# A change to a kernel

A Trainium2 kernel in raw Bass. Each change is traced through the code before it is run; then its result is given, and at the end why.

## The inputs

From the reference program:

~~~python
D_MODEL = 1024
BATCH = 1
SEQ = 256
DEPTH = 1
DEC_BATCH = 1
DEC_SEQ = 2048
PAST_LEN = 256
GRID_W = 64
MIX_GLA = 512
MIX_CONV = 512
GLA_HEADS = 4
GLA_DK = 64
GLA_DV = MIX_GLA // GLA_HEADS
GLA_KEY = GLA_HEADS * GLA_DK
GATE_RANK = 16
GATE_TAU = 16.0
CHUNK = 64
CONV_W = 31
N_EXPERTS = 16
EC_FACTOR = 2
D_EXPERT = 1024
EPS = 1e-6
IN_COLS = 2 * GLA_KEY + 2 * MIX_GLA + 2 * GATE_RANK + 2 * MIX_CONV
kernel_name = 'hymba_gla_conformer_ec_diffusion_step'
_drawn_inputs = setup_inputs
def setup_inputs(seed: int = 0) -> dict:
    key = jax.random.key(seed)
    ks = jax.random.split(key, 28)
    def nrm(k, shape, s):
        return jax.random.normal(k, shape, jnp.float32) * s
    st_shape = (DEC_BATCH, DEPTH, GLA_HEADS, GLA_DK, GLA_DV)
    return {
        'x_prompt': nrm(ks[0], (BATCH, SEQ, D_MODEL), 1.0),
        'x_sample': nrm(ks[1], (DEC_BATCH, DEC_SEQ, D_MODEL), 1.0),
        'state_gla_fwd': nrm(ks[2], st_shape, 1.0),
        'state_gla_bwd': nrm(ks[3], st_shape, 1.0),
        'c': nrm(ks[4], (DEC_BATCH, D_MODEL), 1.0),
        'c_ctx': nrm(ks[5], (D_MODEL,), 1.0),
        'norm_mix_g': 1.0 + nrm(ks[6], (DEPTH, D_MODEL), 0.05),
        'norm_ffn_g': 1.0 + nrm(ks[7], (DEPTH, D_MODEL), 0.05),
        'norm_final_g': 1.0 + nrm(ks[8], (D_MODEL,), 0.05),
        'w_mod': nrm(ks[9], (DEPTH, D_MODEL, 6 * D_MODEL), 0.5 * D_MODEL ** -0.5),
        'b_mod': nrm(ks[10], (DEPTH, 6 * D_MODEL), 0.01),
        'w_in': nrm(ks[11], (DEPTH, D_MODEL, IN_COLS), D_MODEL ** -0.5),
        'w_decay_f': nrm(ks[12], (DEPTH, GATE_RANK, GLA_KEY), GATE_RANK ** -0.5),
        'b_decay_f': nrm(ks[13], (DEPTH, GLA_KEY), 0.1),
        'w_decay_b': nrm(ks[14], (DEPTH, GATE_RANK, GLA_KEY), GATE_RANK ** -0.5),
        'b_decay_b': nrm(ks[15], (DEPTH, GLA_KEY), 0.1),
        'gla_norm_g': 1.0 + nrm(ks[16], (DEPTH, GLA_DV), 0.05),
        'conv_w': nrm(ks[17], (DEPTH, CONV_W, MIX_CONV), CONV_W ** -0.5),
        'conv_b': nrm(ks[18], (DEPTH, MIX_CONV), 0.01),
        'conv_ln_g': 1.0 + nrm(ks[19], (DEPTH, MIX_CONV), 0.05),
        'conv_ln_b': nrm(ks[20], (DEPTH, MIX_CONV), 0.01),
        'w_out': nrm(ks[21], (DEPTH, MIX_GLA + MIX_CONV, D_MODEL), (MIX_GLA + MIX_CONV) ** -0.5),
        'w_router': nrm(ks[22], (DEPTH, D_MODEL, N_EXPERTS), D_MODEL ** -0.5),
        'w_e_gate': nrm(ks[23], (DEPTH, N_EXPERTS, D_MODEL, D_EXPERT), D_MODEL ** -0.5),
        'w_e_up': nrm(ks[24], (DEPTH, N_EXPERTS, D_MODEL, D_EXPERT), D_MODEL ** -0.5),
        'w_e_down': nrm(ks[25], (DEPTH, N_EXPERTS, D_EXPERT, D_MODEL), D_EXPERT ** -0.5),
    }
def setup_inputs(seed=0):
    import zlib
    import numpy as np
    out = dict(_drawn_inputs(seed))
    spreads = {}
    factors = {'state_gla_fwd': 8.0,
     'state_gla_bwd': 8.0,
     'norm_ffn_g': 4.396,
     'gla_norm_g': 5.885,
     'conv_b': 8.0,
     'conv_ln_g': 6.408,
     'conv_ln_b': 8.0}
    for name, (base, spread) in spreads.items():
        noise = np.random.default_rng([zlib.crc32(name.encode()), seed]).standard_normal(out[name].shape)
        drawn = base * np.exp(spread * noise) if base else spread * noise
        out[name] = __import__('jax').numpy.asarray(drawn.astype(out[name].dtype))
    for name, factor in factors.items():
        out[name] = (out[name] * factor).astype(out[name].dtype)
    return out
~~~

## The kernel

This version passes the check below. Parts that the changes do not touch are left out, as marked.

~~~python
import concourse.bass as bass
from concourse import mybir
from contextlib import ExitStack
D = 1024
KC = D // 128
TP, TL = 256, 2048
NTOK = TP + TL
NTILE = NTOK // 128
BT = 512
NBLK = TL // BT
H, DK, DV, CH = 4, 64, 128, 64
RANK = 16
CW = 31
# ... lines 14 to 32 left out
class Sig:
    def __init__(self, sem, p, l=None, base=0):
        self.sem, self.p, self.l, self.base = sem, p, p if l is None else l, base
    def again(self, p, l=None):
        return Sig(self.sem, p, l, self.base + self.p + NBLK * self.l)
# ... lines 38 to 40 left out
class Blk:
# ... lines 42 to 49 left out
    def at(self, sig, j):
        return sig.base + j if self.prompt else self.i * sig.l + (sig.base + sig.p + j)
# ... lines 52 to 59 left out
def hybrid_layer(nc, x_prompt, x_sample, state_gla_fwd, state_gla_bwd, c, c_ctx, norm_mix_g, norm_ffn_g,
# ... lines 61 to 63 left out
    f32, f32r, bf16, u32 = mybir.dt.float32, mybir.dt.float32r, mybir.dt.bfloat16, mybir.dt.uint32
# ... lines 65 to 67 left out
    AX = mybir.AxisListType
    ctx = ExitStack()
    with ctx:
# ... lines 71 to 88 left out
        keep = sb("keep", [128, 2, 128], u32)
# ... lines 90 to 104 left out
        ids = sb("ids", [128, NE, 3], u32)
        ids_g, ids_s = sb("ids_g", [128, 3], u32), sb("ids_s", [128, 3], u32)
# ... lines 107 to 122 left out
        with ExitStack() as st:
            wo_hl = group(st, "wo_hl", [128, 2, KC, D], f32r)
            cat_hl = group(st, "cat_hl", [128, 2, KC, BT], f32r)
            work3 = group(st, "work_out", [128, WORK3])
        with ExitStack() as st:
            raw5, hl5, act_hl5 = weights_group(st, "exp")
            work5 = group(st, "work_exp", [128, WORK])
        psum = [ctx.enter_context(nc.psum_tensor(f"bank{i}", [128, 512], f32)) for i in range(8)]
        h_hl = act_hl[:, 0:2 * KC * BT].rearrange("p (s k t) -> p s k t", s=2, k=KC)
        xe_hl = act_hl5[:, 0:2 * KC * CAP].rearrange("p (s k t) -> p s k t", s=2, k=KC)
        he_hl = act_hl5[:, 2 * KC * CAP:4 * KC * CAP].rearrange("p (s k t) -> p s k t", s=2, k=KC)
        W2 = carve(work, WORK, [("x", 4 * D), ("A", H * BT), ("B", H * BT), ("C", H * BT), ("q", H * BT), ("k", H * BT),
                    ("u", 4 * BT), ("kT", 512), ("pf", 512), ("pb", 512), ("pp", 512), ("oi", 2 * 512),
                    ("S", 9 * 512), ("acc", 4 * BT), ("r", 2 * BT), ("cl", H * BT // CH)])
        W2["v"], W2["z"] = W2["k"], W2["kT"]
        vecs, w_cv = W2["A"][0:112, 0:128], W2["A"][0:CW, 128:640]
        wz = W2["A"][:, 640:640 + KC * 2 * RANK].rearrange("p (k c) -> p k c", k=KC)
        x_t = W2["x"].rearrange("p (b d) -> p b d", b=4)
        m_row = W2["B"][0:2, :]
        v_t = W2["v"].rearrange("p (t c) -> p t c", t=4)
        oi_t = W2["oi"].rearrange("p (b h t) -> p b h t", b=2, h=H)
        S_t = W2["S"].rearrange("p (n c) -> p n c", n=9)
        W3 = carve(work3, WORK3, [("q", H * BT), ("cat", KC * BT), ("r", H * BT), ("S", 9 * 512), ("sq", 4 * BT),
                                  ("rs", BT), ("x", 2 * D), ("xn", 2 * D), ("h2", 2 * KC * 128), ("gt1", 2 * D),
                                  ("wrA", 2 * KC * NE), ("brow", 2 * NE), ("selc", 25)])
        S3 = W3["S"].rearrange("p (n c) -> p n c", n=9)
        x3 = W3["x"].rearrange("p (b d) -> p b d", b=2)
        xn3 = W3["xn"].rearrange("p (b d) -> p b d", b=2)
        h2T = W3["h2"].rearrange("p (b k t) -> p b k t", b=2, k=KC)
        gt1 = W3["gt1"].rearrange("p (c d) -> p c d", c=2)
        wrA = W3["wrA"].rearrange("p (c k e) -> p c k e", c=2, k=KC)
        brow = W3["brow"].rearrange("p (c e) -> p c e", c=2)
        selc = W3["selc"].rearrange("p (h c) -> p h c", h=5)
        diag = W3["sq"].rearrange("p (j c) -> p j c", j=16)
        wstage = [W3[n].rearrange("p (k c) -> p k c", k=2) for n in ("x", "xn", "h2")]
        def part(name, m, h):
            return W3[name][:, h * BT:h * BT + T3[m]]
        def cat_f(m):
            return W3["cat"].rearrange("p (k t) -> p k t", k=KC)[:, :, 0:T3[m]]
        m_t = work[:, 8192:8192 + MOD1 * KC * 512].rearrange("p (n k c) -> p n k c", n=MOD1, k=KC)
# ... lines 163 to 170 stand in the diff
        KT = carve(work5[:, WORK - TAIL:WORK], TAIL, [("same", 64), ("below", 64), ("e8", 8), ("a8", 8), ("et", 16),
                                                      ("ia", 8), ("ib", 8), ("ip", CAPP // 2), ("lat", NL), ("pr", 2)])
        same_e, below_e = (KT[n].bitcast(bf16).rearrange("p (g e) -> p g e", e=NE) for n in ("same", "below"))
        own_e8, own_a8, own_et, lat_id = KT["e8"], KT["a8"], KT["et"], KT["lat"]
        iota_a, iota_b, iota_p = (KT[n].bitcast(f16) for n in ("ia", "ib", "ip"))
        pr_id = KT["pr"].bitcast(f16).rearrange("p (t c) -> p t c", c=2)
        N_CONST = 45
        SEG = ((0, 128), (128, 256), (256, 384))
        cnt_b = W4["cnt"].bitcast(bf16)
        A4, B4, Bt4 = (W4[n].bitcast(f16).rearrange("p (t e a) -> p t e a", e=NE, a=16) for n in ("A", "B", "Bt"))
        ohp = W4["ohp"].bitcast(f16).rearrange("p (t e s) -> p t e s", t=2, e=NE)
        W5 = carve(work5, WORK, [("raw2", 2 * KC * 256), ("xg", 3 * (D + NE)), ("h32", 2 * CAP), ("sg", 2 * CAP),
                    ("hx", 2 * CAP), ("yT", 4 * CAP), ("y", 3 * D), ("gate", 4)])
        xg = W5["xg"].rearrange("p (t d) -> p t d", t=3)
        h32e = W5["h32"].rearrange("p (b t) -> p b t", b=2)
        sg_t = W5["sg"].rearrange("p (b t) -> p b t", b=2)
        hx_t = W5["hx"].rearrange("p (b t) -> p b t", b=2)
        yT_t = W5["yT"].rearrange("p (b t) -> p b t", b=4)
        y_t = W5["y"].rearrange("p (t d) -> p t d", t=3)
        raw2 = W5["raw2"].rearrange("p (s k c) -> p s k c", s=2, k=KC)
        gate_t = W5["gate"]
        stat6 = logits.rearrange("p t e -> p (t e)")
        W6 = carve(work5, WORK, [("x", NTILE * D), ("g", D), ("junk", 2 * D)])
        x6 = W6["x"].rearrange("p (b d) -> p b d", b=NTILE)
        FIN = (0, 2, 6, 12, NTILE)
        V_C, V_CTX, V_GM, V_GF, V_BM, V_CB, V_LG, V_LB, V_GN, V_BD = 0, 8, 16, 24, 32, 80, 84, 88, 92, 93
        NV = 97
        s_alone = sem("s_alone")
        s_vec = sem("s_vec")
        s_cst = sem("s_cst")
        s_vconst = sem("s_vconst")
        s_vT, s_col = sem("s_vT"), sem("s_col")
        s_silc = sem("s_silc")
        s_wz = sem("s_wz")
        s_m1 = [sem(f"s_m1_{j}") for j in range(MOD1)]
        s_mu, s_mr = sig("s_mu", MOD1 + 1, MODB + 1), sig("s_mr", MOD1, MODB // 2)
        s_modv = sig("s_modv", 1)
        s_raw = [sem("s_raw0"), sem("s_raw1")]
        s_wst = [sem("s_wst0"), sem("s_wst1")]
        s_w = [[sig(f"s_w{i}{q}", 0, 16 * (NPROJ // 2)) for q in range(2)] for i in range(2)]
# ... lines 211 to 220 left out
        s_g, s_cum = sig("s_g", 1), sig("s_cum", 2)
        s_cl = sig("s_cl", 3)
        s_D = sig("s_D", 1)
        s_ex = sig("s_ex", 3)
        s_kfb, s_qfb = sig("s_kfb", 2), sig("s_qfb", 2)
        s_dk = sig("s_dk", 3)
        s_sg, s_u, s_conv = sig("s_sg", 4), sig("s_u", 4), sig("s_conv", TAPS)
        s_v, s_r = sig("s_v", 2, 4), sig("s_r", 4)
        s_kt, s_kte = sig("s_kt", 2, 4), sig("s_kte", 2, 4)
        s_sf, s_sb = sig("s_sf", 2, 4), sig("s_sb", 2, 4)
        s_pf, s_pb, s_pp = sig("s_pf", 2, 4), sig("s_pb", 2, 4), sig("s_pp", 2, 4)
        s_upd, s_ue, s_fs = sig("s_upd", 4, 8), sig("s_ue", 4, 8), sig("s_fs", 4, 8)
        s_c0, s_c1 = sig("s_c0", 1), sig("s_c1", 1)
        s_oi, s_oe = sig("s_oi", 2, 4), sig("s_oe", 2, 4)
        s_qst, s_sst, s_cstr = sig("s_qst", 16), sig("s_sst", 32, 16), sig("s_cstr", 16)
        s_ost = [sig("s_ost0", 16, 32), sig("s_ost1", 16, 32)]
        s_rst = [sig("s_rst0", 32), sig("s_rst1", 32)]
        s_st = sem("s_st")
        r_qS, r_o, r_r, r_c = sem("r_qS"), sem("r_o"), sem("r_r"), sem("r_c")
        r_wh, r_wl = sem("r_wh"), sem("r_wl")
        r_sel, r_dg, r_gt, r_gr = sem("r_sel"), sem("r_dg"), sem("r_gt"), sem("r_gr")
        r_wr, r_br = sem("r_wr"), sem("r_br")
        r_c0, r_bs, r_c1, r_nst = sem("r_c0"), sem("r_bs"), sem("r_c1"), sem("r_nst")
        r_in, r_o1, r_sq, r_me, r_xc, r_csq = (sem("r_in"), sem("r_o1"), sem("r_sq"), sem("r_me"), sem("r_xc"),
                                               sem("r_csq"))
        r_st, r_sr, r_rc, r_bc = sem("r_st"), sem("r_sr"), sem("r_rc"), sem("r_bc")
        r_or, r_on, r_cn, r_si = sem("r_or"), sem("r_on"), sem("r_cn"), sem("r_si")
        r_y, r_x2, r_ev, r_ro, r_lg = sem("r_y"), sem("r_x2"), sem("r_ev"), sem("r_ro"), sem("r_lg")
        r_T, r_hi, r_lo = s_uh.again(0), s_hhi.again(0), s_hlo.again(0)
        r_wo = [Sig(s_m1[i], 0, 0, 16) for i in range(3)]
        r_x = [s_xin[0].again(16, 32), s_xin[1].again(16, 32)]
        r_s2, r_r2, r_i2, r_xn, r_xT = (s_sq.again(2, 4), s_rt.again(2, 4), s_rstd.again(2, 4), s_xn.again(2, 4),
                                        s_xT.again(2, 4))
        r_x2st, r_h2st = [sem("r_x2st0"), sem("r_x2st1")], [sem("r_h2st0"), sem("r_h2st1")]
        def upto(eng, sig_, n):
            eng.wait_ge(sig_.sem, sig_.base + n)
        def piece(m, t, half):
            i = 2 * half + t if NT3[m] == 2 else (3 * half + t if t < 3 else 6 + half)
            return 2 * G3[m] + i + 1
        k_v, k_e, k_af, k_c = sem("k_v"), sem("k_e"), sem("k_af"), sem("k_c")
        k_m, k_cnt = sem("k_m"), sem("k_cnt")
# ... lines 262 to 268 stand in the diff
        e_si, e_h, e_hhi, e_hlo = sem("e_si"), sem("e_h"), sem("e_hhi"), sem("e_hlo")
        e_yT, e_yt, e_yev, e_sc = sem("e_yT"), sem("e_yt"), sem("e_yev"), sem("e_sc")
        e_u = sem("e_u")
        def halves_done(e, j, q):
            return 2 * NEXP * e + (2 * j + q + 1)
        f_x, f_sq, f_rt, f_rc, f_y, f_st = ([sem(f"f_x{i}") for i in range(len(FIN) - 1)], r_s2.again(NTILE),
                                                 r_r2.again(NTILE), r_i2.again(NTILE), sem("f_y"),
                                                 sem("f_st"))
        def stage_end(eng, n):
            eng.drain().then_inc(s_ph, 1)
            eng.wait_ge(s_ph, 5 * n)
        block = ctx.enter_context(nc.Block())
        w_in_v = w_in[0].rearrange("(k p) c -> p k c", p=128)
        w_out_v = w_out[0].rearrange("(k p) c -> p k c", p=128)
        w_mod_v = w_mod[0].rearrange("(k p) c -> p k c", p=128)
        def slot(base, j):
            return (base + j) % 2
        def turn(base, per, i, j):
            return (base + j) // 2 + (per // 2) * i if not isinstance(i, int) or i else (base + j) // 2
        def wait_pos(eng, s, v):
            if isinstance(v, int) and v <= 0:
                return
            eng.wait_ge(s, v)
        @block.sync
        def _(sp):
            for r, n, a in ((V_C, 8, c[0]), (V_CTX, 8, c_ctx), (V_GM, 8, norm_mix_g[0]), (V_GF, 8, norm_ffn_g[0]),
                            (V_BM, 48, b_mod[0]), (V_CB, 4, conv_b[0]), (V_LG, 4, conv_ln_g[0]),
                            (V_LB, 4, conv_ln_b[0]), (V_GN, 1, gla_norm_g[0])):
                sp.dma_start(vecs[r:r + n, :], a.rearrange("(a b) -> a b", b=128)).then_inc(s_vec, 16)
            for a, o in ((b_decay_f, 0), (b_decay_b, 64)):
                sp.dma_start(vecs[V_BD:V_BD + 4, o:o + 64], a[0].rearrange("(h k) -> h k", h=H)).then_inc(s_vec, 16)
            sp.dma_start(w_cv[:, :], conv_w[0]).then_inc(s_vec, 16)
            sp.dma_start(wr[:, :, :], w_router[0].rearrange("(k p) e -> p k e", p=128)).then_inc(s_vec, 16)
            sp.dma_start(wz[:, :, :], w_in_v[:, :, OZ:OZ + 2 * RANK]).then_inc(s_vec, 16)
            sp.wait_ge(s_cst, 3)
            for a, r, o in ((w_decay_f, 0, 0), (w_decay_b, RANK, 64)):
                sp.dma_start(wdec[r:r + RANK, :].rearrange("r (h c) -> r h c", h=H)[:, :, o:o + 64],
                             a[0].rearrange("r (h k) -> r h k", h=H)).then_inc(s_vec, 16)
            for t in range(2):
                sp.dma_start(x_t[:, t, :], x_prompt[0][128 * t:128 * t + 128, :]).then_inc(s_xin[t].sem, 16)
            for j in range(MOD1):
# ... lines 310 to 487 left out
        def _(act):
# ... lines 489 to 506 left out
            def x_square(b, pb):
# ... lines 508 to 510 left out
                for t in range(b.NT):
                    b.wait(act, s_xin[t], 16)
                    b.wait(act, s_sq, t)
                    act.activation(W2["r"], x_t[:, t, :], ACT.Square, accum_out=stat[:, t:t + 1]).then_inc(s_sq.sem, 1)
# ... lines 515 to 535 left out
            def stage2(b, nb):
                n = 0 if b.prompt else b.i + 1
                T = b.T
# ... lines 539 to 566 left out
                act.activation(W2["A"][:, 0:H * T], W2["A"][:, 0:H * T], ACT.Exp, scale=1.0 / TAU).then_inc(s_ex.sem, 1)
# ... lines 568 to 616 left out
            def mod_row(b, q):
                b.wait(act, s_mu, 2 * q + 2)
                act.activation(W2["A"][0:2, 512 * q:512 * q + 512], psum[2 + q][0:2, :], ACT.Copy).then_inc(s_mr.sem, 1)
# ... lines 620 to 704 left out
            def token(g):
                act.wait_ge(r_x2, g + 1)
                act.activation(xn3[:, g % 2, :], x3[:, g % 2, :], ACT.Square, accum_out=stat[:, g % 4:g % 4 + 1])\
# ... lines 708 to 836 left out
            for t in range(NTILE):
                act.wait_ge(f_x[sum(t >= z for z in FIN[1:])], 32 if t < FIN[1] else 16)
                if t >= 2:
                    act.wait_ge(f_sq.sem, f_sq.base + t - 1)
                act.activation(W6["junk"][:, D * (t % 2):D * (t % 2) + D], x6[:, t, :], ACT.Square,
                               accum_out=stat6[:, t:t + 1]).then_inc(f_sq.sem, 1)
                act.wait_ge(f_sq.sem, f_sq.base + t + 1)
# ... lines 844 to 846 left out
        def _(pool):
            made = [0]
            def step():
# ... lines 850 to 852 left out
            step()
            pool.memset(ones[:, :], 1.0).then_inc(s_cst, 1)
            step()
            pool.memset(wdec[:, :], 0.0).then_inc(s_cst, 1)
            step()
            pool.memset(reset[:, :], 1.0).then_inc(s_cst, 1)
            step()
            pool.affine_select(out=ident[:, :], in_=ident[:, :], compare_op=ALU.not_equal, fill=1.0, base=0,
                               pattern=[[-1, 128]], channel_multiplier=1).then_inc(s_cst, 1)
            step()
            pool.memset(reset[0:64, :].rearrange("p (n t) -> p n t", t=CH)[:, :, 0:1], 0.0).then_inc(s_cst, 1)
            step()
            pool.memset(reset[64:128, :].rearrange("p (n t) -> p n t", t=CH)[:, :, CH - 1:CH], 0.0).then_inc(s_cst, 1)
            step()
            kf, kb = W2["r"][:, 0:128], W2["r"][:, BT:BT + 128]
            for m in (kf, kb):
                pool.memset(m, 1.0).then_inc(s_cst, 1)
                step()
            for m, cm, st in ((kf, -1, 1), (kb, 1, -1)):
                pool.affine_select(out=m, in_=m, compare_op=ALU.is_ge, fill=0.0, base=0,
                                   pattern=[[st, 128]], channel_multiplier=cm).then_inc(s_cst, 1)
                step()
            for m in (kf, kb):
                pool.memset(m[0:64, 64:128], 0.0).then_inc(s_cst, 1)
                step()
                pool.memset(m[64:128, 0:64], 0.0).then_inc(s_cst, 1)
                step()
            pool.tensor_copy(keep[:, 0, :], kf).then_inc(s_cst, 1)
            step()
            pool.tensor_copy(keep[:, 1, :], kb).then_inc(s_cst, 1)
            step()
            pool.memset(eps[:, :], EPS).then_inc(s_cst, 1)
            step()
# ... lines 886 to 933 left out
            def routing_constants():
                def chain(ins):
                    n_c[0] += 1
                    ins.then_inc(k_c, 1)
# ... lines 938 to 941 left out
                for g in range(8):
                    chain(pool.affine_select(out=same_e[:, :, :], in_=same_e[:, :, :], compare_op=ALU.not_equal,
                                             fill=1.0, base=-NE * g, pattern=[[0, 8], [-1, NE]], channel_multiplier=1))
                for g in range(7):
                    chain(pool.affine_select(out=below_e[:, g + 1:8, :], in_=below_e[:, g + 1:8, :],
                                             compare_op=ALU.not_equal, fill=1.0, base=-NE * g,
                                             pattern=[[0, 7 - g], [-1, NE]], channel_multiplier=1))
                for own, n in ((own_e8, 16), (own_et, 8)):
                    cols = 128 // n
                    chain(pool.memset(own[:, :], 1.0))
                    chain(pool.affine_select(out=own[:, :], in_=own[:, :], compare_op=ALU.is_ge, fill=0.0, base=0,
                                             pattern=[[-n, cols]], channel_multiplier=1))
                    chain(pool.affine_select(out=own[:, :], in_=own[:, :], compare_op=ALU.is_ge, fill=0.0, base=n - 1,
                                             pattern=[[n, cols]], channel_multiplier=-1))
                chain(pool.memset(own_a8[:, :], 0.0))
                for g in range(16):
                    chain(pool.affine_select(out=own_a8[:, :], in_=own_a8[:, :], compare_op=ALU.not_equal, fill=1.0,
                                             base=-8 * g, pattern=[[-1, 8]], channel_multiplier=1))
                for out, pattern, cm in ((iota_a[:, :], [[16, 16]], 0), (iota_b[:, :], [[1, 16]], 0),
                                         (iota_p[:, :], [[1, CAPP]], 0), (lat_id[:, :], [[128, NL]], 1),
                                         (pr_id[:, :, :], [[128, 2], [0, 2]], 1)):
                    chain(pool.iota(out, pattern, base=0, channel_multiplier=cm, allow_small_or_imprecise_dtypes=True))
# ... lines 964 to 984 left out
            def expert(e, last):
# ... lines 986 to 996 left out
                for t, n in ((0, 128), (1, 128), (2, CAPP)):
                    pool.indirect_dma_start(x2_rows[:, :], bass.IndirectOffsetOnAxis(ap=ids_s[0:n, t:t + 1], axis=0),
                                            y_t[0:n, t, :], None, compute_op=ALU.add).then_inc(e_sc, 16)
# ... lines 1000 to 1012 left out
        def _(pe):
# ... lines 1014 to 1021 left out
            def three(out, lh, ll, rh, rl, first, last_):
# ... lines 1023 to 1025 left out
            def proj_half(b, j, q):
# ... lines 1027 to 1031 left out
                for k in range(KC):
                    w = hl[:, s, q, :, k, :]
                    last = three(psum[2 * (j % 2) + q][:, 0:b.T], w[:, 0], w[:, 1], h_hl[:, 0, k, 0:b.T],
                                 h_hl[:, 1, k, 0:b.T], k == 0, k == KC - 1)
                last.then_inc(s_uh.sem, 1)
            def value_half(b, j, q):
# ... lines 1038 to 1043 left out
                for t in (2 * q, 2 * q + 1):
                    for k in range(KC):
                        a = h_hl[:, :, k, 128 * t:128 * t + 128]
                        last = three(psum[2 * (j % 2) + q][:, 256 * (t % 2):256 * (t % 2) + 256], a[:, 0], a[:, 1],
# ... lines 1048 to 1060 left out
            def stage2(b, nb):
                T = b.T
                b.wait(pe, s_pb, 0)
                b.wait(pe, s_hlo, b.NT)
                for k in range(KC):
                    last = three(psum[6][0:2 * RANK, 0:T], wz_hl[:, 0, k, :], wz_hl[:, 1, k, :], h_hl[:, 0, k, 0:T],
# ... lines 1067 to 1134 left out
            def mod_back(b):
                wait_alone(pe, s_alone, s_mr.sem, b.at(s_mr, MODB // 2))
                for j in range(2 * MODB):
                    last = pe.transpose(psum[2][:, 2 * j:2 * j + 2], W2["A"][0:2, 128 * j:128 * j + 128],
                                        ident[0:2, 0:2])
                last.then_inc(s_mu.sem, 1)
            def scores(b, t):
                T = b.T
# ... lines 1143 to 1147 left out
                for h in range(H):
                    last = pe.transpose(psum[4][:, 128 * h:128 * h + 128],
                                        W2["A"][:, h * T + 128 * t:h * T + 128 * t + 128], ident[:, :])
# ... lines 1151 to 1176 left out
            def inter(m):
                T = T3[m]
# ... lines 1179 to 1207 left out
            def spread(m):
                pe.wait_ge(r_rc, m + 1)
                for h in range(5):
# ... lines 1211 to 1216 left out
                    pe.matmul(psum[6 + h % 2][:, 0:T3[m]], ident[0:5, h:h + 1].broadcast_to([5, 128]), W3["rs"][0:5, 0:T3[m]], start=True,
                              stop=True).then_inc(r_bc, 1)
            def out_half(g, q):
# ... lines 1220 to 1228 left out
                for k in range(KC):
# ... lines 1230 to 1232 left out
                    last = three(psum[2 * (g % 2) + q][:, :], a[:, 0], a[:, 1], wo_hl[:, 0, k, 512 * q:512 * q + 512],
# ... lines 1234 to 1251 left out
            def prologue():
# ... lines 1253 to 1258 left out
                for c in range(2):
                    for k in range(KC):
                        last = pe.matmul(psum[5][:, NE * c:NE * c + NE],
                                         mod[:, 24 + k, c:c + 1].broadcast_to([128, 128]), wr[:, k, :],
# ... lines 1263 to 1290 left out
                out_half(g0 + 2, 0)
                row_T(g0 + 1)
                if prep:
                    spread(prep)
                out_half(g0 + 2, 1)
                router(g0 + 1)
                out_half(g0 + 3, 0)
                row_T(g0 + 2)
                out_half(g0 + 3, 1)
                router(g0 + 2)
            p, first, final = Blk(), Blk(0), Blk(NBLK - 1)
            pe.wait_ge(s_col, 2)
            x_T(p, None, 0)
            x_T(p, None, 1)
            pe.wait_ge(s_silc, 1)
            for j in range(MOD1):
                pe.wait_ge(s_m1[j], 16)
                for k in range(KC):
                    last = pe.matmul(psum[4 + j][0:2, :], scond[:, :, k], m_t[:, j, k, :], start=(k == 0),
                                     stop=(k == KC - 1))
                last.then_inc(s_mu.sem, 1)
            pe.wait_ge(s_mr.sem, MOD1)
            for j in range(4 * MOD1):
                last = pe.transpose(psum[7][:, 2 * j:2 * j + 2], m_row[:, 128 * j:128 * j + 128], ident[0:2, 0:2])
            last.then_inc(s_mu.sem, 1)
            pe.wait_ge(s_wz, 2)
            stage2(p, first)
            for i in range(NBLK - 1):
                stage2(Blk(i), Blk(i + 1))
            stage2(final, None)
            stage_end(pe, 1)
            prologue()
            for m in range(NBLK + 1):
                stage3(m)
            row_T(NTILE - 1)
            router(NTILE - 1)
            stage_end(pe, 2)
            same, below = (m[:, :, :].rearrange("p g e -> p (g e)") for m in (same_e, below_e))
            pe.wait_ge(k_v, 5)
            for g in range(2):
                pe.transpose(psum[0][:, 128 * g:128 * g + 128], W4["aff"][:, 2 * NE + 128 * g:2 * NE + 128 * g + 128],
# ... lines 1332 to 1347 stand in the diff
              .then_inc(k_T, 1)
            pe.wait_ge(k_tab, TAB_P)
            for e in range(NE):
                for t in range(2):
                    last = pe.matmul(psum[5][0:CAPP, 2 * e:2 * e + 2], ohp[:, t, e, :], pr_id[:, t, :], start=(t == 0),
                                     stop=(t == 1))
            last.then_inc(k_cnt, 1)
            for t in range(NL):
                pe.wait_ge(k_bt, t + 1)
                for g in range(2):
                    last = pe.matmul(psum[3 + g][:, 0:128], A4[:, t, 8 * g:8 * g + 8].rearrange("p e a -> p (e a)"),
                                     Bt4[:, t, 8 * g:8 * g + 8].rearrange("p e b -> p (e b)"), start=(t == 0),
                                     stop=(t == NL - 1))
            last.then_inc(k_cnt, 1)
            for g in range(2):
                pe.wait_ge(k_tab, TAB_Z + g + 1)
                pe.matmul(psum[6 * g][:, 0:16], W4["Z"][:, 128 * g:128 * g + 128], own_et[:, :], start=True,
                          stop=True).then_inc(k_cnt, 1)
            def gather_T(e, k):
                if k == 0:
                    pe.wait_ge(e_gat, 48 * e + 48)
                wait_pos(pe, e_xh, 8 * e + max(k - 1, 0))
                for t in range(3):
                    last = pe.transpose(psum[4 + k % 2][:, 128 * t:128 * t + 128], xg[:, t, 128 * k:128 * k + 128],
                                        ident[:, :])
                last.then_inc(e_xk, 1)
            def out_T(e, d):
                pe.wait_ge(e_yT, 8 * e + (d + 1))
                wait_pos(pe, e_yev, 8 * e + max(d - 1, 0))
                for t, n in ((0, 128), (1, 128), (2, CAPP)):
                    last = pe.transpose(psum[6 + d % 2][0:n, 128 * t:128 * t + 128],
                                        yT_t[:, d % 4, 128 * t:128 * t + n], ident[:, :])
                last.then_inc(e_yt, 1)
            def expert(e, before, last_e):
                for j in range(NEXP):
                    s = j % 2
                    if j < 8:
                        rhs, bank = xe_hl, (0 if j % 2 == 0 else 2)
                    else:
                        rhs, bank = he_hl, 2 * (j % 2)
                    for q in range(2):
# ... lines 1389 to 1400 left out
                        for k in range(KC):
# ... lines 1402 to 1406 left out
                            last = three(psum[bank + q][:, 0:CAP], w[:, 0], w[:, 1], rhs[:, 0, k, :], rhs[:, 1, k, :],
# ... lines 1408 to 1428 left out
        def _(dve):
# ... lines 1430 to 1436 left out
            def mod_tiles(b, t0, cnt):
                b.wait(dve, s_mu, MOD1 + 1 if b.prompt else MODB + 1)
                bias = col[:, bass.ds(V_BM + t0, cnt)].unsqueeze(2).broadcast_to([128, cnt, 2])
                dve.tensor_tensor(mod[:, bass.ds(t0, cnt), :],
                                  psum[7 if b.prompt else 2][:, 0:2 * cnt].rearrange("p (t c) -> p t c", c=2),
                                  bias, ALU.add).then_inc(s_modv.sem, 1)
            def norm_scale(n, m0, g, A):
                dve.tensor_scalar(A[:, :, :], mod[:, m0:m0 + 8, :], 1.0, None, ALU.add).then_inc(s_vconst, 1)
                dve.wait_ge(s_vconst, 2 * n - 1)
                dve.tensor_tensor(A[:, :, :], A[:, :, :], col[:, g:g + 8].unsqueeze(2).broadcast_to([128, 8, 2]),
# ... lines 1447 to 1460 left out
            def stage2(b, nb):
                T, NC = b.T, b.NC
                A, B, C = (W2[x][:, 0:H * T] for x in "ABC")
# ... lines 1464 to 1467 left out
                for h in range(H):
                    b.wait(dve, s_dec, h + 1)
                    dve.tensor_scalar(A[:, h * T:(h + 1) * T], psum[4 + h][:, 0:T], col[:, V_BD + h:V_BD + h + 1], 0.0,
                                      ALU.add, ALU.min).then_inc(s_min.sem, 1)
# ... lines 1472 to 1477 left out
                dve.tensor_tensor(A, A, B, ALU.subtract).then_inc(s_g.sem, 1)
# ... lines 1479 to 1481 left out
                dve.tensor_tensor_scan(C[0:64], rs[0:64], A[0:64], 0.0, ALU.mult, ALU.add).then_inc(s_cum.sem, 1)
                dve.tensor_tensor_scan(C[64:128, ::-1], rs[64:128, ::-1], A[64:128, ::-1], 0.0, ALU.mult, ALU.add)\
# ... lines 1484 to 1491 left out
                dve.tensor_tensor(A.rearrange("p (n t) -> p n t", t=CH),
                                  cl.unsqueeze(2).broadcast_to([128, H * NC, CH]), cv, ALU.subtract)\
# ... lines 1494 to 1498 left out
                dve.tensor_tensor(A, A, W2["k"][:, 0:H * T], ALU.mult).then_inc(s_dk.sem, 1)
# ... lines 1500 to 1551 left out
            def taps(b, first_, end):
                rl = b.T if b.prompt else GRID
                for done in range(first_, end):
                    pair, n, q = done // (2 * CW), done % (2 * CW) // 2, done % 2
                    ct, w = 2 * pair + q, ORDER[n]
                    off = w - CW // 2
                    uu = W2["u"][:, ct * BT:ct * BT + b.T].rearrange("p (r t) -> p r t", t=rl)
                    ac = W2["acc"][:, ct * b.T:(ct + 1) * b.T].rearrange("p (r t) -> p r t", t=rl)
                    if n == 0:
                        b.wait(dve, s_u, ct + 1)
                        b.wait(dve, s_cstr, 0)
                        dve.tensor_scalar(ac, uu, wcv[:, ct, w:w + 1], col[:, V_CB + ct:V_CB + ct + 1], ALU.mult,
                                          ALU.add).then_inc(s_conv.sem, 1)
                        continue
                    b.wait(dve, s_conv, done - 1)
                    a0, a1 = max(0, -off), rl - max(0, off)
                    dve.scalar_tensor_tensor(out=ac[:, :, a0:a1], in0=uu[:, :, a0 + off:a1 + off],
                                             scalar=wcv[:, ct, w:w + 1], in1=ac[:, :, a0:a1], op0=ALU.mult,
                                             op1=ALU.add).then_inc(s_conv.sem, 1)
            def masks(b, t):
                for q, s, d, name in ((0, s_sf, s_pf, "pf"), (1, s_sb, s_pb, "pb")):
# ... lines 1573 to 1576 left out
                    dve.copy_predicated(W2[name].rearrange("p (h i) -> p h i", h=H),
                                    keep[:, q, :].unsqueeze(1).broadcast_to([128, H, 128]),
# ... lines 1579 to 1582 left out
                dve.tensor_tensor(W2["pp"], W2["pf"], W2["pb"], ALU.add).then_inc(s_pp.sem, 1)
            def states(b, t):
                n = 0 if b.prompt else b.i + 1
                for cc in (2 * t, 2 * t + 1):
# ... lines 1587 to 1591 left out
                    for h in range(H):
                        last = dve.scalar_tensor_tensor(
                            out=S_t[0:64, cc + 1, 128 * h:128 * h + 128], in0=S_t[0:64, cc, 128 * h:128 * h + 128],
                            scalar=dec[0:64, n, h, cc:cc + 1], in1=S_t[0:64, cc + 1, 128 * h:128 * h + 128],
                            op0=ALU.mult, op1=ALU.add)
                    last.then_inc(s_fs.sem, 1)
            def back_states(m, c0, c1):
# ... lines 1599 to 1606 left out
                for i in range(c0, c1):
                    cc = NC - 1 - i
                    wait_pos(dve, r_bs, 2 * G3[m] + i)
                    for h in range(H):
                        last = dve.scalar_tensor_tensor(
                            out=S3[64:128, cc, 128 * h:128 * h + 128], in0=S3[64:128, cc + 1, 128 * h:128 * h + 128],
                            scalar=dec[64:128, n, h, cc:cc + 1], in1=S3[64:128, cc, 128 * h:128 * h + 128],
                            op0=ALU.mult, op1=ALU.add)
# ... lines 1615 to 1621 left out
            def centre(m):
                dve.wait_ge(r_me, m + 1)
                for ct in range(4):
                    x = cat_f(m)[:, 4 + ct, :]
                    dve.scalar_tensor_tensor(out=x, in0=psum[6][:, 0:T3[m]], scalar=-1.0 / 512, in1=x, op0=ALU.mult,
                                             op1=ALU.add).then_inc(r_xc, 1)
            def add_inter(m):
                dve.wait_ge(r_o, 16 * (m + 1))
                for h in range(H):
                    dve.wait_ge(r_in, 4 * m + h + 1)
                    o = cat_f(m)[:, h, :]
                    dve.tensor_tensor(o, psum[7 - h % 2][:, 0:T3[m]], o, ALU.add).then_inc(r_o1, 1)
# ... lines 1634 to 1655 left out
            def residual(g):
# ... lines 1657 to 1667 left out
                dve.tensor_tensor(x3[:, g % 2, :], x3[:, g % 2, :], xn3[:, g % 2, :], ALU.add).then_inc(r_x2, 1)
# ... lines 1669 to 1671 left out
            def logit(g):
                m = M_OF[g]
                dve.wait_ge(r_ro, g + 1)
                dve.tensor_tensor(logits[:, ROW3[m] // 128 + g - G3[m], :], psum[2 * (g % 2)][:, 0:NE],
                                  brow[:, 0 if m == 0 else 1, :], ALU.add).then_inc(r_lg, 1)
            def prologue():
# ... lines 1678 to 1680 left out
                for c in range(2):
                    dve.tensor_tensor(wrA[:, c], wr[:, :, :], A2[:, :, c:c + 1].broadcast_to([128, KC, NE]),
# ... lines 1683 to 1728 left out
                logit(g0)
                inverse(g0 + 1)
                if prep:
                    stat_recips(prep)
                    scale_all(prep)
                residual(g0 + 2)
                logit(g0 + 1)
                inverse(g0 + 2)
                logit(g0 + 2)
            x_rstd(p)
            mod_tiles(p, 0, 4 * MOD1)
            p.wait(dve, s_modv, 1)
            norm_scale(1, 8, V_GM, A1)
            stage2(p, first)
            for i in range(NBLK - 1):
                stage2(Blk(i), Blk(i + 1))
            stage2(final, None)
            final.wait(dve, s_modv, 1)
            norm_scale(2, 32, V_GF, A2)
            stage_end(dve, 1)
            prologue()
            for m in range(NBLK + 1):
                stage3(m)
            residual(NTILE - 1)
            inverse(NTILE - 1)
            logit(NTILE - 1)
            stage_end(dve, 2)
            link_n = [0]
            def link(ins):
                link_n[0] += 1
                ins.then_inc(k_v, 1)
                dve.wait_ge(k_v, link_n[0])
            def te(name):
                return W4[name].rearrange("p (t e) -> p t e", e=NE)
            aff = te("aff")
            link(dve.tensor_reduce(W4["mx"], logits[:, :, :], AX.X, ALU.max))
            link(dve.tensor_tensor(aff, logits[:, :, :], W4["mx"].unsqueeze(2).broadcast_to([128, NTILE, NE]),
                                   ALU.subtract))
            dve.wait_ge(k_e, 1)
            link(dve.tensor_reduce(W4["sm"], aff, AX.X, ALU.add))
# ... lines 1769 to 1797 stand in the diff
                return ins
            count(W4["gt"], ALU.is_gt, (0, 256), 0, 0)
            count(W4["gt"], ALU.is_gt, (256, 384), 1, 1)
            for q in range(3):
                ins = count(W4["eq"], ALU.is_equal, SEG[q], q // 2, 2 + q)
# ... lines 1803 to 1809 stand in the diff
            link(dve.tensor_tensor(lim[:, 2:3], need[:, 1:2], psum[1][:, 10:11], ALU.subtract))
            link(dve.tensor_tensor(lim[:, 1:2], lim[:, 1:2], psum[1][:, 2:3], ALU.subtract))
            for q, (a, z) in enumerate(SEG):
                ins = dve.scalar_tensor_tensor(out=W4["eq"][:, a:z], in0=W4["scan"][:, a:z], scalar=lim[:, q:q + 1],
                                               in1=W4["eq"][:, a:z], op0=ALU.is_le, op1=ALU.mult)
            link(ins)
            link(dve.tensor_tensor(W4["sel"], W4["gt"], W4["eq"], ALU.add))
            with nc.allow_low_precision(reason="counts up to 128 are whole numbers that bfloat16 holds"):
                dve.tensor_reduce(cnt_b[:, 0:3], W4["sel"].rearrange("p (q t) -> p q t", q=3), AX.X, ALU.add)\
# ... lines 1819 to 1825 stand in the diff
                ins = dve.scalar_tensor_tensor(out=W4["pos"][:, a:z], in0=W4["scan"][:, a:z], scalar=base[:, q:q + 1],
                                               in1=W4["off"][:, a:z], op0=ALU.add, op1=ALU.add)
            ins.then_inc(k_m, 1)
            dve.wait_ge(k_T, 2)
            pa, pb = W4["pa"].bitcast(f16), W4["pb"].bitcast(f16)
            link(dve.tensor_copy(pa[:, 256:288], psum[2][:, 256:288]))
            dve.tensor_tensor(ohp, pa[:, 256:288].rearrange("p (t e) -> p t e", t=2).unsqueeze(3)
                              .broadcast_to([128, 2, NE, CAPP]),
                              iota_p[:, :].unsqueeze(1).unsqueeze(1).broadcast_to([128, 2, NE, CAPP]), ALU.is_equal)\
               .then_inc(k_tab, 1)
            slot = W4["scan"].bitcast(u32)[:, 0:256]
            link(dve.tensor_copy(slot, psum[2][:, 0:256]))
            link(dve.tensor_scalar(slot, slot, 0xFFFFFF0, None, ALU.bitwise_and))
            link(dve.tensor_copy(pa[:, 0:256], slot))
            link(dve.tensor_tensor(pb[:, 0:256], psum[2][:, 0:256], pa[:, 0:256], ALU.subtract))
            for t in range(0, NL, 4):
                for dst, src, io in ((A4, pa, iota_a), (B4, pb, iota_b)):
                    dve.tensor_tensor(dst[:, t:t + 4].rearrange("p t e a -> p (t e) a"),
                                      src[:, NE * t:NE * t + 4 * NE].unsqueeze(2).broadcast_to([128, 4 * NE, 16]),
                                      io[:, :].unsqueeze(1).broadcast_to([128, 4 * NE, 16]), ALU.is_equal)\
                       .then_inc(k_tab, 1)
            dve.wait_ge(k_cnt, CNT_P)
            dve.tensor_copy(ids[0:CAPP, :, 2], psum[5][0:CAPP, 0:2 * NE].rearrange("p (e c) -> p e c", c=2)[:, :, 0])\
               .then_inc(k_tab, 1)
            dve.wait_ge(k_cnt, CNT_L)
            for g in range(2):
                own, x8 = W4["own"][:, 128 * g:128 * g + 128], W4["x8"][:, 16 * g:16 * g + 16]
                link(dve.tensor_tensor(own.rearrange("p (e b) -> p e b", b=16),
                                       psum[3 + g][:, 0:128].rearrange("p (e b) -> p e b", b=16),
                                       own_e8[:, :].unsqueeze(2).broadcast_to([128, 8, 16]), ALU.mult))
                link(dve.tensor_reduce(x8, own.rearrange("p (e b) -> p b e", b=16), AX.X, ALU.add))
                dve.tensor_tensor(W4["Z"][:, 128 * g:128 * g + 128].rearrange("p (a b) -> p a b", b=16),
                                  x8.unsqueeze(1).broadcast_to([128, 8, 16]),
                                  own_a8[:, :].unsqueeze(2).broadcast_to([128, 8, 16]), ALU.mult).then_inc(k_tab, 1)
            for g in range(2):
                dve.wait_ge(k_cnt, CNT_IL + g + 1)
                dve.tensor_scalar(ids[:, 8 * g:8 * g + 8, 0:2],
                                  psum[6 * g][:, 0:16].rearrange("p (e t) -> p e t", t=2), float(TP), None,
                                  ALU.add).then_inc(k_tab, 1)
            def elo(e, j):
                s = j % 4
# ... lines 1867 to 1872 left out
            def gather_mod(e, k):
                dve.wait_ge(e_xk, 8 * e + (k + 1))
                wait_pos(dve, e_xlo, 8 * e + max(k - 1, 0))
                for a, z, cnd in ((0, CAPL, 1), (CAPL, CAP, 0)):
                    last = dve.tensor_scalar(h32e[:, k % 2, a:z], psum[4 + k % 2][:, a:z], A2[:, k, cnd:cnd + 1],
                                             mod[:, 24 + k, cnd:cnd + 1], ALU.mult, ALU.add)
# ... lines 1879 to 1942 left out
            for t in range(NTILE):
                dve.wait_ge(f_rt.sem, f_rt.base + t + 1)
                dve.reciprocal(stat6[:, 2 * NTILE + t:2 * NTILE + t + 1], stat6[:, NTILE + t:NTILE + t + 1])\
                   .then_inc(f_rc.sem, 1)
                dve.wait_ge(f_rc.sem, f_rc.base + t + 1)
# ... lines 1948 to 1955 left out
def kernel(**inputs):
# ... lines 1957 to 1966 left out
    for i, (shape, dtype) in enumerate(_OUTS):
# ... lines 1968 to 1972 left out
~~~

## The check

Each version is built for the chip and then run in the instruction-level simulator with its race detector on. The run must end, and the outputs must be finite and agree with the reference within bounds. A version can fail by a data race, a semaphore race, a deadlock, NaN or inf, wrong values, a read of memory that it has not written, or a refusal by the build. The simulator fills memory that was never written with NaN and refuses most reads of bytes that still belong to an earlier tile.

## Change 1, to the kernel above

~~~diff
--- before.py
+++ after.py
@@ -163,8 +163,8 @@
         TE = NTILE * NE
         NL, TT = TL // 128, TL // 8
         W4 = carve(work5, WORK - 320, [("moe", 13400), ("aff", TE), ("mx", NTILE), ("sm", NTILE), ("affT", 384), ("gt", 384),
-                    ("eq", 384), ("sel", 384), ("scan", 384), ("off", 384), ("pos", 384), ("cand", 2), ("cnx", 2),
-                    ("fail", 2), ("kk", 2), ("need", 2), ("lim", 3), ("base", 3), ("cnt", 4), ("pa", TE // 2),
+                    ("eq", 384), ("sel", 384), ("scan", 384), ("off", 384), ("pos", 384), ("cand", 2), ("three", 6),
+                    ("step", 3), ("ok", 6), ("pass", 2), ("kk", 2), ("need", 2), ("lim", 3), ("base", 3), ("cnt", 6), ("pa", TE // 2),
                     ("pb", TE // 2), ("A", NL * 16 * NE // 2), ("B", NL * 16 * NE // 2), ("Bt", NL * 16 * NE // 2),
                     ("ohp", 2 * NE * CAPP // 2), ("own", 2 * 128), ("x8", 2 * 16), ("Z", 2 * 128)])
         TAIL = 320
@@ -262,7 +262,7 @@
         k_T = sem("k_T")
         k_tab, k_bt = sem("k_tab"), sem("k_bt")
         TAB_P, TAB_L, TAB_Z, TAB_IL = 1, 1, 10, 14
-        CNT_P, CNT_L, CNT_IL = 33, 34, 34
+        CNT_P, CNT_L, CNT_IL = 18, 19, 19
         e_raw = [sem(f"e_raw{i}") for i in range(4)]
         e_ids, e_gat, e_gate = sem("e_ids"), sem("e_gat"), sem("e_gate")
         e_xk, e_xh, e_xhi, e_xlo = sem("e_xk"), sem("e_xh"), sem("e_xhi"), sem("e_xlo")
@@ -1332,16 +1332,16 @@
                              ident[:, :])
             pe.transpose(psum[0][0:2 * NE, 256:384], W4["aff"][:, 0:2 * NE], ident[:, :]).then_inc(k_T, 1)
             pe.wait_ge(k_c, N_CONST)
-            for i in range(30):
+            for i in range(15):
                 pe.wait_ge(k_m, i + 1)
-                pe.matmul(psum[1][:, 0:2], same, cnt_b[:, 0:2], start=True, stop=True).then_inc(k_cnt, 1)
-            pe.wait_ge(k_m, 31)
+                pe.matmul(psum[1][:, 0:6], same, cnt_b[:, 0:6], start=True, stop=True).then_inc(k_cnt, 1)
+            pe.wait_ge(k_m, 16)
             pe.matmul(psum[1][:, 0:4], same, cnt_b[:, 0:4], start=True, stop=True)
             pe.matmul(psum[1][:, 8:12], below, cnt_b[:, 2:6], start=True, stop=True).then_inc(k_cnt, 1)
-            pe.wait_ge(k_m, 32)
+            pe.wait_ge(k_m, 17)
             pe.matmul(psum[1][:, 16:20], same, cnt_b[:, 0:4], start=True, stop=True)
             pe.matmul(psum[1][:, 24:28], below, cnt_b[:, 0:4], start=True, stop=True).then_inc(k_cnt, 1)
-            pe.wait_ge(k_m, 33)
+            pe.wait_ge(k_m, 18)
             for g in range(2):
                 pe.transpose(psum[2][:, 128 * g:128 * g + 128], W4["pos"][:, 128 * g:128 * g + 128], ident[:, :])
             pe.transpose(psum[2][:, 256:256 + 2 * NE], W4["pos"][0:2 * NE, 256:384], ident[0:2 * NE, 0:2 * NE])\
@@ -1769,29 +1769,45 @@
             link(dve.reciprocal(W4["sm"], W4["sm"]))
             link(dve.tensor_tensor(aff, aff, W4["sm"].unsqueeze(2).broadcast_to([128, NTILE, NE]), ALU.mult))
             affT, cand = W4["affT"], W4["cand"].bitcast(u32)
-            cnx, fail = W4["cnx"].bitcast(u32), W4["fail"].bitcast(u32)
+            ok, passed, step = W4["ok"], W4["pass"].bitcast(u32), W4["step"].bitcast(u32)
+            three = W4["three"].rearrange("p (s c) -> p s c", s=2)
             link(dve.memset(affT[:, 256:384], -1.0))
             dve.memset(W4["kk"][:, 0:1], float(CAPL))
             dve.memset(W4["kk"][:, 1:2], float(CAPP))
             dve.memset(cnt_b[:, :], 0.0)
             dve.memset(ids[:, :, :], 0)
-            link(dve.memset(cand, 1 << 29))
+            for c in range(3):
+                dve.memset(step[:, c:c + 1], (c + 1) << 28)
+            dve.memset(cand, 0)
+            for c in range(3):
+                ins = dve.memset(W4["three"].bitcast(u32).rearrange("p (s c) -> p s c", s=2)[:, :, c:c + 1], (c + 1) << 28)
+            link(ins)
             dve.wait_ge(k_T, 1)
             dve.tensor_copy(affT[:, 0:256], psum[0][:, 0:256])
             link(dve.tensor_copy(affT[0:2 * NE, 256:384], psum[0][0:2 * NE, 256:384]))
             def count(out, op, seg, s, c):
                 return dve.tensor_scalar(out[:, seg[0]:seg[1]], affT[:, seg[0]:seg[1]], W4["cand"][:, s:s + 1], 0.0, op,
                                          ALU.add, accum_out=cnt_b[:, c:c + 1])
-            for i in range(30):
-                b = 29 - i
-                count(W4["eq"], ALU.is_ge, (0, 256), 0, 0)
-                count(W4["eq"], ALU.is_ge, (256, 384), 1, 1).then_inc(k_m, 1)
+            for i in range(15):
+                b = 28 - 2 * i
+                for s, (a, z) in enumerate(((0, 256), (256, 384))):
+                    for c in range(3):
+                        ins = dve.tensor_scalar(W4["eq"][:, a:z], affT[:, a:z], three[:, s, c:c + 1], 0.0, ALU.is_ge,
+                                                ALU.add, accum_out=cnt_b[:, 3 * s + c:3 * s + c + 1])
+                ins.then_inc(k_m, 1)
                 if b:
-                    link(dve.tensor_scalar(cnx, cand, 1 << (b - 1), None, ALU.bitwise_xor))
+                    link(dve.tensor_scalar(step, step, 2, None, ALU.logical_shift_right))
                 dve.wait_ge(k_cnt, i + 1)
-                link(dve.tensor_tensor(fail, psum[1][:, 0:2], W4["kk"], ALU.is_lt))
-                link(dve.scalar_tensor_tensor(out=cand, in0=fail, scalar=b, in1=cnx if b else cand,
-                                              op0=ALU.logical_shift_left, op1=ALU.bitwise_xor))
+                link(dve.tensor_tensor(ok.rearrange("p (s c) -> p s c", s=2),
+                                       psum[1][:, 0:6].rearrange("p (s c) -> p s c", s=2),
+                                       W4["kk"].unsqueeze(2).broadcast_to([128, 2, 3]), ALU.is_ge))
+                link(dve.tensor_reduce(W4["need"], ok.rearrange("p (s c) -> p s c", s=2), AX.X, ALU.add))
+                link(dve.tensor_copy(passed, W4["need"]))
+                link(dve.scalar_tensor_tensor(out=cand, in0=passed, scalar=b, in1=cand, op0=ALU.logical_shift_left,
+                                              op1=ALU.bitwise_or))
+                if b:
+                    link(dve.tensor_tensor(three.bitcast(u32), cand.unsqueeze(2).broadcast_to([128, 2, 3]),
+                                           step.unsqueeze(1).broadcast_to([128, 2, 3]), ALU.bitwise_or))
             def scans(src):
                 for a, z in SEG:
                     ins = dve.tensor_tensor_scan(W4["scan"][:, a:z], ones[:, :], W4[src][:, a:z], 0.0, ALU.mult, ALU.add)
@@ -1803,7 +1819,7 @@
             ins.then_inc(k_m, 1)
             link(dve.memset(W4["off"], 0.0))
             link(scans("eq"))
-            dve.wait_ge(k_cnt, 31)
+            dve.wait_ge(k_cnt, 16)
             need, lim, base = W4["need"], W4["lim"], W4["base"]
             link(dve.tensor_tensor(need, W4["kk"], psum[1][:, 0:2], ALU.subtract))
             dve.tensor_tensor(lim[:, 0:2], need[:, 0:1].broadcast_to([128, 2]), psum[1][:, 8:10], ALU.subtract)
@@ -1819,7 +1835,7 @@
                    .then_inc(k_m, 1)
             dve.tensor_scalar(W4["off"], W4["sel"], -1.0, -4096.0, ALU.add, ALU.mult)
             link(scans("sel"))
-            dve.wait_ge(k_cnt, 32)
+            dve.wait_ge(k_cnt, 17)
             link(dve.tensor_scalar(base, psum[1][:, 24:27], -1.0, None, ALU.add))
             link(dve.tensor_tensor(base[:, 1:2], base[:, 1:2], psum[1][:, 16:17], ALU.add))
             for q, (a, z) in enumerate(SEG):
~~~

### Trace

1. Hunks, in order.
- `W4`: drops `cnx` and `fail`; adds `three` 6, `step` 3, `ok` 6, `pass` 2; `cnt` goes from 4 to 6 words.
- Constants: `CNT_P, CNT_L, CNT_IL` become 18, 19, 19.
- PE: 15 search matmuls of six columns into `psum[1][:, 0:6]`; the later `k_m` waits become 16, 17, 18.
- DVE: initial values for `step`, `cand` and `three`; 15 trips with six counts each into `eq` and `cnt_b`, then a digit update.
- DVE waits on `k_cnt` become 16 and 17.

2. Space. The new small fields add 23 words and 8 go away, so growth is 15 words. `W2` lives in the same `WORK` length and needs 27168 words by its printed list, so `WORK - 320` is at least 26848. `W4`, with `CAPP` taken as 32, comes to about 23935 words. `CAPP` itself is in an omitted line, but it would have to grow greatly to matter. Each field is whole 4-byte words, so every u32 or bf16 view starts aligned. This closes.

3. Semaphore counts. The loop gives `k_m` 1 to 15. The eq counts bring 16, the selection count 17, and the `pos` write 18. PE waits `i + 1`, then 16, 17, 18. `k_cnt` gets 15 from the loop, 16 from the tie matmuls, 17 from the selection, 18 from the `ohp` product (`CNT_P`), 19 from the list product (`CNT_L`), and 20 and 21 from the last two. DVE waits `CNT_IL + g + 1` = 20, 21. `k_m` and `k_cnt` agree. `pe.wait_ge(k_v, 5)` precedes the changed links: the five links up to the `aff` multiply still come first.

4. Does the search compute the same threshold? Trip 0 has b = 28 and `three` = 0x10000000, 0x20000000, 0x30000000. Three monotone passes sum to a digit 0 to 3, and `cand |= digit << 28`. Meanwhile `step` shifts right by 2, giving c << 26, and `three = cand | step`. Trip 7 has b = 14 and `step` = c << 14. Trip 14 has b = 0, with no shift and no `three` update. Fifteen digits cover bits 29 to 0, which include 0x3F800000, the pattern of 1.0. The largest candidate, 0x3FFFFFFF, is a finite float. The digit is right: `is_ge` against `kk` is the negation of the old `is_lt`.

5. Are the number formats exact? Per-partition counts reach at most 256, which bfloat16 holds. `ok` is 0 or 1, `need` is at most 3, and `tensor_copy(passed, W4["need"])` turns it into an integer before the shift. Shifts and ORs use u32 throughout, and the Trainium skill's page on DVE scalar operands and raw-bit mode says these keep raw bits exactly. The initial memsets are small integers times 1 << 28, exact in fp32.

6. Operands. `ok` reads one PSUM tensor and the SBUF `kk`, so only one PSUM input. Both inputs of the `three` update are [128, 2, 3] after broadcast. The matmul has six moving columns and both operands are bf16. The initial memsets of `step`, `cand` and `three` are all followed by `link(ins)`, so these three are written before their first read.

7. Does old data in `cnt_b` column 5 harm the tie pass? `below` multiplies `cnt_b[:, 2:6]` into `psum[1][:, 8:12]`. Column 5 holds the last search count, where the old code held zero. It lands in column 11, while the readers take 8:10 and 10:11. Harmless.

8. Cross-engine reuse. In trip i the last count increments `k_m`, PE reads `cnt_b`, and DVE waits `k_cnt` at `i + 1` before reading PSUM. The next six counts come after that wait, so `cnt_b` is free. PE overwrites columns 0:6 only after the next `k_m`, issued behind `link` of the `ok` read. `three` is rewritten after `k_cnt`, when its readers have finished. `step` is rewritten only after the preceding `three` update was linked. These all close.

9. Neighbours inside one trip. The new body is `for c in range(3): ins = dve.tensor_scalar(W4["eq"][:, a:z], ... accum_out=cnt_b[:, 3 * s + c:3 * s + c + 1])`. For s = 0, the instructions c = 0, 1, 2 each write `eq[:, 0:256]`. For s = 1, three more each write `eq[:, 256:384]`. The accumulator columns are distinct, 0 to 5, but the main outputs are the same bytes. Only the sixth carries `then_inc(k_m, 1)`, and DVE waits on nothing between the six. The old body wrote `(0, 256)` once and `(256, 384)` once, disjoint, with `link` and `k_cnt` waits before the next trip. Each trip now has four unguarded write-after-write pairs.

10. Does anything order those pairs? The Trainium skill's VectorE page gives a strict FIFO queue and a drain as a start-to-start gap, and says the gap is not a data-visibility fence. A completion semaphore is one of the cures it names for a same-engine read-after-write. On silicon the values of `eq` here are scrap, so the counts would probably be right. The check, however, concerns accesses to one memory that nothing orders. ACT's `x_square` puts `b.wait(act, s_sq, t)` before each Square into the shared scrap `W2["r"]`, whose `stat` columns differ, so that wait serves the rewrite of `r`. The last stage alternates two halves of `junk` and waits for `t - 1`. Both treat a same-engine rewrite of scrap as needing a completion wait.

11. Could partial in-order credit cover it? The unlinked `lim[:, 0:2]` write is followed by a linked write of `lim[:, 2:3]`, and only then is `lim[:, 1:2]` rewritten. That shows a later increment covering an earlier write, but a wait still stands before the rewrite. In the six counts no wait exists at all, so no such credit reaches c = 1 from c = 0.

12. Weighing. Arithmetic, counts, operands and space all hold. The one fault left is c = 1 of trip 0 rewriting `eq[:, 0:256]` with no wait on c = 0, present on every schedule. It would be met before any output is compared. What stays uncertain is whether the detector reports two same-engine writes issued in order; the kernel's own waits on scrap buffers favour that it does. The forecast is a data race on `W4["eq"]`.

Verdict before the run: it fails with a data race (chance of passing: 30 in 100).

### Result

The version failed with a data race.

~~~text
RaceCondition: Single-core race (core 0)
WRITE(work_exp) without proper synchronization with prior op WRITE(work_exp) which is DVE instruction #1343, but this WRITE is only synchronized with DVE instructions through #1342.
Prior Instruction I-14402 : DVE TensorScalarPtr wait:S[k_v]>=8 out=[dt.float32@work_exp_set+14492:[[27400, 128], [1, 256]], dt.bfloat16@work_exp_set+32882:[[54800, 128], [1, 1]]] in=[dt.float32@work_exp_set+13724:[[27400, 128], [1, 256]], dt.float32@work_exp_set+16414:[[27400, 128], [1, 1]], 0] op0=AluOpType.is_ge reverse0=False op1=AluOpType.add reverse1=False apply_transpose=False is_tensor_scalar_addr=False is_scalar_tensor_tensor=False is_tensor_tensor_scan=False negate_second_output=False 
Current Instruction I-14403 : DVE TensorScalarPtr out=[dt.float32@work_exp_set+14492:[[27400, 128], [1, 256]], dt.bfloat16@work_exp_set+32883:[[54800, 128], [1, 1]]] in=[dt.float32@work_exp_set+13724:[[27400, 128], [1, 256]], dt.float32@work_exp_set+16415:[[27400, 128], [1, 1]], 0] op0=AluOpType.is_ge reverse0=False op1=AluOpType.add reverse1=False apply_transpose=False is_tensor_scalar_addr=False is_scalar_tensor_tensor=False is_tensor_tensor_scan=False negate_second_output=False 
~~~

## Why change 1 failed

Another version passed the same check. Against the failing version:

~~~diff
--- before.py
+++ after.py
@@ -1792,7 +1792,7 @@
                 b = 28 - 2 * i
                 for s, (a, z) in enumerate(((0, 256), (256, 384))):
                     for c in range(3):
-                        ins = dve.tensor_scalar(W4["eq"][:, a:z], affT[:, a:z], three[:, s, c:c + 1], 0.0, ALU.is_ge,
+                        ins = dve.tensor_scalar(W4["A"][:, 3 * a + (z - a) * c:3 * a + (z - a) * (c + 1)], affT[:, a:z], three[:, s, c:c + 1], 0.0, ALU.is_ge,
                                                 ALU.add, accum_out=cnt_b[:, 3 * s + c:3 * s + c + 1])
                 ins.then_inc(k_m, 1)
                 if b:
~~~

The six counts of a trip share scrap. For `s = 0`, the calls `c = 0, 1, 2` each write their comparison result to `W4["eq"][:, a:z]` with a = 0, z = 256, and nothing waits between them.

The message names the first pair. I-14402 writes 256 words at 14492 and accumulates at bf16 element 32882. I-14403 writes the same 256 words and accumulates at 32883. Summing `W4` gives `eq` = 13724 + 768 = 14492, `three` = 16414 and `cnt` = 16441, which is element 32882. I-14402 waits `S[k_v]>=8`, and eight links precede the loop, so this is trip 0, c = 0 against c = 1. I-14403 carries no wait and is synchronized only through DVE #1342, while the prior write is #1343.

The deciding rule, as the message shows it: a VectorE rewrite of bytes that an earlier VectorE instruction wrote needs a completion wait or an explicit drain between them. The old body wrote each `eq` range once per trip and then waited on `k_cnt`.

The repaired line writes `W4["A"]` at 0, 256, 512, then 768, 896, 1024, ending at 1152 of 2048 words. The six ranges are disjoint, and `k_cnt` stands before the next trip. This cures the overlap.

Only the checker objects: by the code nothing reads the search comparisons in `eq`, the counts go to distinct columns, and the later `is_equal` counts rewrite `eq` after waits. The chip was not run.

The trace in hindsight. The forecast was right. Steps 9 and 10 decided it: they name the shared `eq[:, 0:256]`, the single `k_m` increment, and the waits that other scrap rewrites carry. Step 12 names the exact pair reported.

One attribution in step 10 is false: the Trainium skill's VectorE page gives the drain and its limits but no strict FIFO queue, which its TensorE page gives; the argument does not change. Step 9's four pairs per trip are the adjacent ones; c = 0 against c = 2 adds two. The 15-word growth, the 23935-word total and the `k_cnt` values recount correctly.

Step 2 assumes `CAPP` is 32, its definition being left out. The doubt in step 12, whether same-engine writes in issue order are reported, is settled for two VectorE writes with nothing between them that orders them: they are. The other version's pass supports steps 3 to 8 on counts, values and operands in the simulator.

To carry over. When one VectorE operation becomes several that keep only their `accum_out`, check the discarded main outputs too: under this checker, two of them on the same bytes need a completion wait or an explicit drain between them, or separate ranges.
